# A change to a kernel

A Trainium2 kernel in raw Bass. Each change is traced through the code before it is run; then its result is given, and at the end why.

## The inputs

From the reference program:

~~~python
D_MODEL = 1024
BATCH = 1
SEQ = 1024
DEPTH = 1
DEC_BATCH = 8
DEC_SEQ = 4
PAST_LEN = 1024
PAGE_SIZE = 128
HEAD_DIM = 64
N_HEADS_A = D_MODEL // HEAD_DIM
D_ATTN = N_HEADS_A * HEAD_DIM
DILATED_BRANCHES = ((128, 1), (512, 4), (2048, 16))
MAX_WINDOW = max(w for w, _ in DILATED_BRANCHES)
BLK = 128
ATTN_SCALE = HEAD_DIM ** -0.5
N_BUCKETS = 32
MAX_EXACT = N_BUCKETS // 2
MAX_DISTANCE = MAX_WINDOW
SSM_HEAD_DIM = 64
N_HEADS_S = D_MODEL // SSM_HEAD_DIM
D_SSM = N_HEADS_S * SSM_HEAD_DIM
SSM_GROUPS = 2
D_STATE = 128
CONV_WIDTH = 4
CONV_DIM = D_SSM + 2 * SSM_GROUPS * D_STATE
SSD_CHUNK = 128
D_MIX = D_ATTN + D_SSM
D_IN_PROJ = 3 * D_ATTN + D_SSM + CONV_DIM + N_HEADS_S
D_FF = 4 * D_MODEL
EPS = 1e-6
kernel_name = 'hymba_dilated_ssd_decoder_step'
_drawn_inputs = setup_inputs
def setup_inputs(seed: int = 0) -> dict:
    key = jax.random.key(seed)
    ks = jax.random.split(key, 24)
    nrm = jax.random.normal
    win_buf = min(MAX_WINDOW, PAST_LEN)
    def gain(k, n):
        return 1.0 + 0.05 * nrm(k, (DEPTH, n), jnp.float32)
    dt0 = jnp.exp(jax.random.uniform(ks[12], (DEPTH, N_HEADS_S), jnp.float32, math.log(1e-3), math.log(1e-1)))
    return {
        'x_prompt': nrm(ks[0], (BATCH, SEQ, D_MODEL), jnp.float32),
        'x_sample': nrm(ks[1], (DEC_BATCH, DEC_SEQ, D_MODEL), jnp.float32),
        'cache_attn_k': nrm(ks[2], (DEPTH, DEC_BATCH, win_buf, N_HEADS_A, HEAD_DIM), jnp.float32),
        'cache_attn_v': nrm(ks[3], (DEPTH, DEC_BATCH, win_buf, N_HEADS_A, HEAD_DIM), jnp.float32),
        'state_conv': nrm(ks[4], (DEPTH, DEC_BATCH, CONV_WIDTH - 1, CONV_DIM), jnp.float32),
        'state_ssm': 0.1 * nrm(ks[5], (DEPTH, DEC_BATCH, N_HEADS_S, SSM_HEAD_DIM, D_STATE), jnp.float32),
        'norm_mix': gain(ks[6], D_MODEL),
        'w_in': nrm(ks[7], (DEPTH, D_MODEL, D_IN_PROJ), jnp.float32) * D_MODEL ** -0.5,
        'q_norm': gain(ks[8], HEAD_DIM),
        'k_norm': gain(ks[9], HEAD_DIM),
        'rel_bias': 0.5 * nrm(ks[10], (N_BUCKETS, N_HEADS_A), jnp.float32),
        'conv_w': nrm(ks[11], (DEPTH, CONV_WIDTH, CONV_DIM), jnp.float32) * CONV_WIDTH ** -0.5,
        'conv_b': 0.01 * nrm(ks[13], (DEPTH, CONV_DIM), jnp.float32),
        'dt_bias': dt0 + jnp.log(-jnp.expm1(-dt0)),
        'a_log': jnp.log(jax.random.uniform(ks[14], (DEPTH, N_HEADS_S), jnp.float32, 1.0, 16.0)),
        'd_skip': 1.0 + 0.1 * nrm(ks[15], (DEPTH, N_HEADS_S), jnp.float32),
        'ssm_norm': gain(ks[16], D_SSM),
        'w_out': nrm(ks[17], (DEPTH, D_MIX, D_MODEL), jnp.float32) * D_MIX ** -0.5,
        'norm_ffn': gain(ks[18], D_MODEL),
        'w_up': nrm(ks[19], (DEPTH, D_MODEL, D_FF), jnp.float32) * D_MODEL ** -0.5,
        'w_down': nrm(ks[20], (DEPTH, D_FF, D_MODEL), jnp.float32) * D_FF ** -0.5,
    }
def setup_inputs(seed=0):
    import zlib
    import numpy as np
    out = dict(_drawn_inputs(seed))
    spreads = {}
    factors = {'q_norm': 8.0, 'conv_b': 2.808}
    for name, (base, spread) in spreads.items():
        noise = np.random.default_rng([zlib.crc32(name.encode()), seed]).standard_normal(out[name].shape)
        drawn = base * np.exp(spread * noise) if base else spread * noise
        out[name] = jnp.asarray(drawn.astype(out[name].dtype))
    for name, factor in factors.items():
        out[name] = (out[name] * factor).astype(out[name].dtype)
    return out
~~~

## The kernel

This version passes the check below. Parts that the changes do not touch are left out, as marked.

~~~python
import math
from contextlib import ExitStack
from dataclasses import dataclass
import numpy as np
import concourse.bass as bass
from concourse import mybir
from concourse.alu_op_type import AluOpType as ALU
ACT = mybir.ActivationFunctionType
F32 = mybir.dt.float32
F32R = mybir.dt.float32r
AX = mybir.AxisListType.X
P = 128
D = 1024
KD = D // P
SEQ = 1024
NT = SEQ // P
NB_DEC, T_DEC = 8, 4
NS = NB_DEC * T_DEC
NTOK = SEQ + NS
# ... lines 20 to 22 left out
NH = D // HD
# ... lines 24 to 28 left out
EPS = 1e-6
# ... lines 30 to 52 left out
C_IDENT, C_UPPER, C_LOWER, C_ONES, C_HEADONE = 0, P, 2 * P, 3 * P, 4 * P
# ... lines 54 to 59 left out
def shape_constants():
# ... lines 61 to 63 left out
    c[:, C_UPPER:C_UPPER + P] = r[:, None] <= r[None, :]
    c[:, C_LOWER:C_LOWER + P] = r[:, None] > r[None, :]
    c[:, C_ONES:C_ONES + P] = 1.0
# ... lines 67 to 78 left out
def distance_constants():
# ... lines 80 to 82 left out
    top = max(w for w, _ in BRANCHES)
# ... lines 84 to 100 left out
        self.part, self.retired, self.unprimed = None, [], []
# ... lines 102 to 117 left out
        self.part = Part(primed)
# ... lines 119 to 130 left out
    def c(self, start, width, rows=P):
        return self.const[0:rows, start:start + width]
# ... lines 133 to 148 left out
class Ring:
    def __init__(self, kit, mem):
        def sb(n, d=F32):
            return mem.enter_context(kit.nc.sbuf_tensor(n, [P, 2, D], d))
# ... lines 153 to 204 left out
def project(kit, block, opened, small, ring, x_hi, x_lo, x_rinv, neg_a):
# ... lines 206 to 210 left out
    with ExitStack() as mem:
        def sb(n, s, d=F32):
            return mem.enter_context(nc.sbuf_tensor(n, s, d))
# ... lines 214 to 223 left out
        sq, rinv, outs = sb("proj_sq", [P, NTOK]), sb("proj_rinv", [P, NTOK]), sb("proj_out", [P, 2, NTOK])
# ... lines 225 to 258 left out
        def _(sp):
# ... lines 260 to 310 left out
        def _(pool):
# ... lines 312 to 324 left out
            def split_sq(t):
# ... lines 326 to 328 left out
                pool.tensor_tensor(sq_lo[:], sq[:], sq_hi[:].bitcast(F32), ALU.subtract).then_inc(sq_split, 1)
# ... lines 330 to 365 left out
        def _(pe):
# ... lines 367 to 412 left out
            for g, (c, w) in enumerate(GROUPS):
                if g == 2:
                    pe.wait_ge(x_floored, 1)
                mm = pe.matmul(ssq[g % 2][:, 0:w], kit.c(C_ONES, P), x_sums[:, c:c + w], start=True, stop=True)
                if g == 1:
                    for t in range(NTT):
                        rows = rows_of(t)
                        mm = pe.matmul(ssq[1][0:rows, RT + t:RT + t + 1], x_sums[:, t * P:t * P + rows],
                                       kit.c(C_ONES, 1), start=True, stop=True)
# ... lines 422 to 457 left out
        def _(act):
# ... lines 459 to 464 left out
            for k in range(KD):
# ... lines 466 to 470 left out
                act.activation((sq, out)[k % 2][:] if k else x_sums[:], x[:, k, :],
# ... lines 472 to 477 left out
            def square(t):
# ... lines 479 to 483 left out
                act.activation(sq[:], raw[:, t % 3, :], ACT.Square).then_inc(squared, 1)
# ... lines 485 to 505 left out
            for g, (c, w) in enumerate(GROUPS):
                act.wait_ge(x_floored, g + 1)
                act.activation(x_rinv[:, c:c + w], x_eps[:, c:c + w], ACT.Sqrt,
                               scale=1.0 / (EPS * HD)).then_inc(x_rooted, 1)
# ... lines 510 to 562 left out
        def _(dve):
# ... lines 564 to 566 left out
            for k in range(KD):
# ... lines 568 to 574 left out
                if k >= 1:
# ... lines 576 to 578 left out
                    dve.tensor_tensor(x_sums[:], x_sums[:], (sq, out)[k % 2][:], ALU.add).then_inc(x_added, 1)
# ... lines 580 to 583 left out
            for g, (c, w) in enumerate(GROUPS):
                dve.wait_ge(x_summed, g + 1)
                if g == 1:
                    dve.tensor_scalar(rtok[:, 0:NT], ssq[1][:, RT:RT + NT], 1.0 / D, EPS, ALU.mult, ALU.add)
                    dve.tensor_scalar(rtok[0:NS, NT:NTT], ssq[1][0:NS, RT + NT:RT + NTT], 1.0 / D, EPS, ALU.mult, ALU.add)
                dve.tensor_scalar(x_eps[:, c:c + w], ssq[g % 2][:, 0:w], EPS * HD / D, EPS * EPS * HD,
# ... lines 590 to 669 left out
def weave(kit, block, opened, v_copied, store_rest, opening, ring, x_hi, x_lo, x_rinv, neg_a):
# ... lines 671 to 682 left out
    def width(n):
        _, g, b = piece[n]
        return P * (HALF - max(b - HALF * g, 0))
    def pe_cost(n):
# ... lines 687 to 691 left out
        return t + sum(0.117 * (qt + 1) for _, qt in score.get(n, ()))
# ... lines 693 to 717 left out
    for n in busy:
        if n in piece:
            busy[n] += 0.16 + 0.00104 * width(n)
        busy[n] += sum(0.18 + 0.134 * (qt + 1) for _, qt in score.get(n, ()))
# ... lines 722 to 724 left out
    evict_at, tap_at, tanh_at, gate_at, store_at = ({} for _ in range(5))
# ... lines 726 to 740 left out
    with ExitStack() as mem:
        def sb(n, s, d=F32):
            return mem.enter_context(nc.sbuf_tensor(n, s, d))
# ... lines 744 to 784 left out
        def _(sp):
# ... lines 786 to 826 left out
        def _(pool):
# ... lines 828 to 849 left out
            pool.tensor_tensor(dta[:], opening.dt[:], neg_a[:].unsqueeze(1).broadcast_to([P, NT, NH]),
# ... lines 851 to 870 left out
        def _(pe):
# ... lines 872 to 949 left out
            for i, m in enumerate((C_UPPER, C_LOWER, C_ONES)):
                pe.matmul(pv_ps[:, i * P:(i + 1) * P], kit.c(m, P), steps, start=True, stop=True)
            pe.matmul(pv_ps[:, 3 * P:4 * P], steps, kit.c(C_UPPER, P), start=True, stop=True).then_inc(opening.sums_made, 1)
# ... lines 953 to 965 left out
        def _(dve):
# ... lines 967 to 1084 left out
        def _(act):
# ... lines 1086 to 1233 left out
class Opening:
    def __init__(self, kit, mem):
        def sb(n, s):
            return mem.enter_context(kit.nc.sbuf_tensor(n, s, F32))
# ... lines 1238 to 1242 left out
WQ = HQ * HD
class Ahead:
    def __init__(self, kit, mem, sems):
        def sb(n, s):
            return mem.enter_context(kit.nc.sbuf_tensor(n, s, F32))
# ... lines 1248 to 1267 left out
                         dram["dt"][SEQ:NTOK, j * HQ:(j + 1) * HQ]).then_inc(self.loaded, 16)
KP = 2
NKT = VT + 1
NKEYS = FAR + DENSE + NS
class Mixed:
    pass
def mixers(kit, block, opening, woven, ahead, skip, y_all, y_sums):
    nc, dram = kit.nc, kit.dram
    R = NH * T_DEC
    NC = NT
    KB = NPAIR // KP
    VS = 3
    with ExitStack() as mem:
        def sb(n, s, d=F32):
            return mem.enter_context(nc.sbuf_tensor(n, s, d))
        def ps(n, w):
            return mem.enter_context(nc.psum_tensor(n, [P, w], F32))
        dt, cum, decays = opening.dt, opening.cum, opening.decays
        zT, b_tok = sb("ssd_z", [P, KD, P]), sb("ssd_btok", [P, 2 * P])
        q_all, bias, bias_new = sb("sa_q", [P, NPAIR, NS]), sb("sa_bias", [R, NKEYS]), sb("sa_biasnew", [R, T_DEC])
        low, den, rden = sb("sa_min", [R, 1]), sb("sa_den", [R, 1]), sb("sa_rden", [P, 1])
        xdt, grown_1, xbc_odd = sb("ssd_xdt", [P, D]), sb("ssd_grown1", [P, NH // 2, P]), sb("ssd_xbc1", [P, XBC_TILES, P])
# ... lines 1290 to 1296 stand in the diff
            pass
        v_lo, v_hi = sb("sa_vlo", [P, VT, D], F32R), sb("sa_vhi", [P, VS, D], F32R)
        state, new_stack = sb("ssd_state", [P, D]), sb("sa_vnew", [P, D], F32R)
        skipped, own = sb("ssd_skip", [P, KD, P]), sb("sa_own", [P, D])
        sq = sb("ssd_sq", [P, KD, P])
        o_tok = ahead.o_tok
        x_ps, in_ps, off_ps = (ps(f"ssd_{n}", 512) for n in ("xturn", "in", "off"))
# ... lines 1304 to 1309 stand in the diff
        (zeroed, x_turned, bcb_made, x_kept, xdt_made, xw_made, btok_kept, cb_masked,
         seg_low, seg_exp, mix_made, in_made, grown_exp, grown_made, skip_made, y_skipped,
         state_made, state_decayed, state_summed, gated, squared, sq_summed, normed, norm_kept, stored) = (
             kit.sems(f"ssd_{n}") for n in (
                 "zeroed", "xturned", "bcb", "xkept", "xdtdone", "xwdone", "btokkept",
                 "cbmasked", "seglow", "segexp", "mixdone", "indone", "grownexp", "growndone",
                 "skipdone", "yskipped", "stdone", "stdecayed", "stsummed", "gated", "squared",
                 "sqsummed", "normsum", "normkept", "stored"))
        k_loaded, v_loaded = kit.sems("sa_kloaded", KB), kit.sems("sa_vloaded", VT)
        common, new_loaded, q_loaded, placed, new_biased = (kit.sems(f"sa_{n}") for n in (
            "common", "newloaded", "qloaded", "placed", "newbias"))
        (k_used, biased, exped, inverted, spread, p_flipped, p_kept, p_split, v_cast, v_split, v_used, owned,
         gathered, o_kept) = (
            kit.sems(f"sa_{n}") for n in (
                "kused", "biased", "exped", "inverted", "spread", "pflipped", "pkept", "psplit", "vcast",
                "vsplit", "vused", "owned", "gathered", "okept"))
        mixed.state_made = state_made
        mixed.k_used, mixed.in_made, mixed.mix_made = k_used, in_made, mix_made
        mixed.state_summed, mixed.y_skipped, mixed.gated = state_summed, y_skipped, gated
        mixed.normed, mixed.norm_kept, mixed.v_used, mixed.owned, mixed.o_kept = normed, norm_kept, v_used, owned, o_kept
        mixed.stored, mixed.skip_made, mixed.v_split, mixed.gathered = stored, skip_made, v_split, gathered
        mixed.t_ps = t_ps
        mixed.scores, mixed.chunks, mixed.values = KB * NB_DEC, NC, VT * NB_DEC
        def heads(ap):
            return ap.rearrange("p (h c) -> p h c", c=HD)
        def per_head(ap, w=HD):
            return ap.unsqueeze(2).broadcast_to([P, ap.shape[1], w])
        def half(g):
            return slice(g * 512, (g + 1) * 512)
        @block.sync
        def _(sp):
            def load_chunk(n):
                j, cols = n % 2, slice(n * P, (n + 1) * P)
                if n >= 2:
                    sp.wait_ge(x_turned, 2 * (n - 1))
                    sp.wait_ge(bcb_made, n - 1)
                    sp.wait_ge(skip_made, n - 1)
                if n >= 3:
                    sp.wait_ge(grown_made, 2 * (n - 2))
                sp.dma_start(xbc[j][:], dram["xbc"][:, cols].rearrange("(f p) t -> p f t", p=P)).then_inc(loaded[j], 16)
            def load_z(n):
                if n:
                    sp.wait_ge(gated, n)
                sp.dma_start(zT[:], dram["z"][:, n * P:(n + 1) * P].rearrange("(f p) t -> p f t", p=P)
                             ).then_inc(z_loaded, 16)
            def load_rows(n):
                if n >= 2:
                    sp.wait_ge(in_made, 2 * (n - 1))
                sp.dma_start(mixm[n % 2][:].rearrange("p h t -> p (h t)"),
                             dram["cum_rows"][n * NH:(n + 1) * NH, :].rearrange("h t -> (h t)").partition_broadcast(P)
                             ).then_inc(rows_loaded[n % 2], 16)
            def load_k(b):
                for u in range(KB):
# ... lines 1363 to 1378 left out
                             qk[:, NPAIR + u * KP:NPAIR + (u + 1) * KP, SEQ:NTOK]).then_inc(q_loaded, 16)
            load_k(0)
            sp.wait_ge(kit.skewed, 16 * 2 * T_DEC)
            sp.dma_start(bias[:, 0:NKEY], dram["bias_sample"]).then_inc(common, 16)
            sp.wait_ge(opening.rows_stored, 16)
            sp.wait_ge(woven.biased, NT * NH)
            sp.wait_ge(woven.flipped, TICKS * NH)
            sp.wait_ge(woven.feat_stored, woven.xbc_stores)
            load_rows(0)
            load_chunk(0)
            sp.wait_ge(woven.multiplied, TICKS * NH)
            load_v(0)
            woven.store_last(sp)
            for i in range(3):
                sp.dma_start(own[i * NS:(i + 1) * NS, :], dram["v"][SEQ:NTOK, :]).then_inc(new_loaded, 16)
            load_rows(1)
            sp.wait_ge(woven.ring.made, woven.dense)
            load_chunk(1)
            sp.wait_ge(woven.feat_stored, woven.stores)
            load_z(0)
            sp.wait_ge(woven.tail_stored, 16)
# ... lines 1400 to 1413 stand in the diff
                    ahead.load(sp, dram)
            sp.wait_ge(state_summed, 2 * NC)
            sp.dma_start(dram["ssm_p"], state[:]).then_inc(stored, 16)
            sp.wait_ge(stored, 16)
        @block.tensor
        def _(pe):
            def sample_scores(b, u):
                if u == 0:
                    pe.wait_ge(placed, 2 * (b + 1))
                    if b:
                        pe.wait_ge(owned, b)
                    else:
                        pe.wait_ge(q_loaded, 16 * (KB + 1))
                pe.wait_ge(k_loaded[u], 16 * (b + 1))
                for c, w in ((0, 512), (512, NKEYS - 512)):
                    for i in range(KP):
                        f = u * KP + i
                        mm = pe.matmul(s_ps[i * R:(i + 1) * R, c:c + w], q_diag[:, f, :], kT[:, u, i, c:c + w],
                                       start=(f < KP), stop=(f >= NPAIR - KP))
                mm.then_inc(k_used, 1)
            def sample_turn(b):
# ... lines 1435 to 1461 left out
            def sample_new_values(b):
                for c in (0, 512):
                    pe.matmul(s_ps[0:R, c:c + 512], p_new[:], new_stack[:, c:c + 512], start=False, stop=False)
            def sample_gather(b):
                pe.wait_ge(owned, b + 1)
                for j in range(QUARTERS):
                    mm = pe.matmul(t_ps[j * NS:(j + 1) * NS, 0:WQ], kit.c(C_SEL + NS - (b + 1) * T_DEC, NS),
                                   own[:, j * WQ:(j + 1) * WQ], start=True, stop=True)
                mm.then_inc(gathered, 1)
            def turn_out():
                pe.wait_ge(o_kept, NB_DEC)
                for half in range(2):
                    mm = pe.transpose(t_ps[:, WQ + half * P:WQ + (half + 1) * P], o_tok[:, half * P:(half + 1) * P], kit.c(C_IDENT, P))
                mm.then_inc(gathered, 1)
            def turn_x(n, g):
                if g == 0:
                    pe.wait_ge(loaded[n % 2], 16 * (n // 2 + 1))
                if 2 * n + g:
                    pe.wait_ge(x_kept, 2 * n + g)
                for f in range(4):
                    mm = pe.transpose(x_ps[:, f * P:(f + 1) * P], xbc[n % 2][:, 4 * g + f, :], kit.c(C_IDENT, P))
                mm.then_inc(x_turned, 1)
# ... lines 1484 to 1490 stand in the diff
                mm.then_inc(normed, 1)
            def states(n, g):
                if 2 * n + g:
                    pe.wait_ge(state_summed, 2 * n + g)
                if g == 0:
                    pe.wait_ge(xw_made, n + 1)
                    pe.wait_ge(btok_kept, n + 1)
                pe.matmul(off_ps[:], b_tok[:, g * P:(g + 1) * P], xw[:, half(g)], start=True,
                          stop=True).then_inc(state_made, 1)
            def inner(n, g):
                if g == 0:
                    pe.wait_ge(x_kept, 2 * n + 2)
                if n:
                    pe.wait_ge(y_skipped, 2 * n + g - 1)
                    pe.wait_ge(grown_made, 2 * n + g - 1)
                    pe.wait_ge(state_summed, 2 * n + g - 1)
                for f in range(4):
                    if f % 2 == 0:
                        pe.wait_ge(mix_made, 4 * n + 2 * g + f // 2 + 1)
                    def out(r):
                        return y_ps[g][r * HD:(r + 1) * HD, f * P:(f + 1) * P]
                    def cols(r):
                        return slice((8 * g + 2 * f + r) * HD, (8 * g + 2 * f + r + 1) * HD)
                    for r in range(2):
                        mm = pe.matmul(out(r), xdt[:, cols(r)], mixm[n % 2][:, 8 * g + 2 * f + r, :], start=True, stop=(n == 0))
                    if n:
                        for r in range(2):
                            mm = pe.matmul(out(r), state[:, cols(r)], grown[g][:, 2 * f + r, :], start=False, stop=True)
                mm.then_inc(in_made, 1)
            def chunk_start(n):
                j = n % 2
# ... lines 1522 to 1528 stand in the diff
                    pe.transpose(misc_ps[:, g * P:(g + 1) * P], xbc[j][:, KD + g, :], kit.c(C_IDENT, P))
                for g in range(2):
                    mm = pe.matmul(misc_ps[:, (2 + g) * P:(3 + g) * P], xbc[j][:, KD + g, :],
                                   xbc[j][:, KD + 2 + g, :], start=True, stop=True)
                mm.then_inc(bcb_made, 1)
            pe.wait_ge(woven.biased, NT * NH)
            for u in range(KB):
                sample_scores(0, u)
            pe.wait_ge(woven.lo_kept, TICKS * NH)
            pe.wait_ge(woven.evicted, 3 * woven.tiles)
            pe.wait_ge(woven.o_split, 2 * NH)
            turn_x(0, 0)
            turn_x(0, 1)
            chunk_start(0)
# ... lines 1543 to 1559 stand in the diff
                    inner(n, 0)
                    states(n, 1)
                    inner(n, 1)
                sample_values(n, 0)
                if n == 0:
                    chunk_start(n + 1)
                sample_values(n, 1)
                if n + 1 < NC:
                    turn_x(n + 1, 0)
                sample_values(n, 2)
                if n == 0:
                    pe.wait_ge(zeroed, 5)
                    pe.wait_ge(v_cast, VS + 1)
                    pe.wait_ge(v_split, VS + 1)
                sample_new_values(n)
                if n + 1 < NC:
                    turn_x(n + 1, 1)
                if n:
                    norm_sums(n - 1)
                sample_values(n, 3)
                sample_values(n, 4)
            mixed.pe_tail = sample_gather, turn_out, norm_sums
        @block.gpsimd
        def _(pool):
# ... lines 1584 to 1601 left out
            def weigh_x(n):
# ... lines 1603 to 1605 left out
                pool.tensor_tensor(heads(xw[:]), heads(xdt[:]), per_head(decays[:, 1, n, :]), ALU.mult).then_inc(xw_made, 1)
            def skip_x(n):
# ... lines 1608 to 1610 left out
                pool.tensor_tensor(skipped[:], xbc[n % 2][:, 0:KD, :],
                                   skip[:].unsqueeze(2).broadcast_to([P, KD, P]), ALU.mult).then_inc(skip_made, 1)
            def sum_squares(n):
                by_group = sq[:].rearrange("p (g f) t -> p g f t", g=2)
# ... lines 1615 to 1618 left out
            def grow(n, g):
                pool.wait_ge(grown_exp, 2 * n + g - 1)
                pool.wait_ge(loaded[n % 2], 16 * (n // 2 + 1))
                pool.tensor_tensor(grown[g][:], grown[g][:],
                                   xbc[n % 2][:, KD + 2 + g, :].unsqueeze(1).broadcast_to([P, NH // 2, P]),
                                   ALU.mult).then_inc(grown_made, 1)
            def decay(n, g):
                pool.wait_ge(in_made, 2 * n + g + 1)
                pool.wait_ge(state_summed, 2 * n + g - 1)
# ... lines 1628 to 1651 left out
            for n in range(NC):
# ... lines 1653 to 1655 left out
                if n + 1 < NC:
# ... lines 1657 to 1660 left out
                if n + 1 < NC:
# ... lines 1662 to 1670 left out
        def _(act):
# ... lines 1672 to 1689 left out
            def keep_b(n):
                act.wait_ge(bcb_made, n + 1)
                if n:
                    act.wait_ge(state_made, 2 * n)
                act.activation(b_tok[:], misc_ps[:, 0:2 * P], ACT.Copy).then_inc(btok_kept, 1)
# ... lines 1695 to 1710 left out
            def exponent(b):
                act.wait_ge(biased, 2 * b + 2)
                act.activation(probs[:, NKEYS:].rearrange("p (s k) -> p s k", s=2),
                               probs[:, NKEYS - NS:NKEYS].unsqueeze(1).broadcast_to([R, 2, NS]), ACT.Exp, bias=low[:],
# ... lines 1715 to 1718 left out
            def square(n):
# ... lines 1720 to 1723 left out
                act.activation(sq[:], y_all[:, :, n * P:(n + 1) * P], ACT.Square).then_inc(squared, 1)
# ... lines 1725 to 1735 left out
            for n in range(NC):
# ... lines 1737 to 1742 left out
                if n + 1 < NC:
                    grow_exp(n + 1, 0)
                    segment_next(n + 1, 0)
                    segment_next(n + 1, 1)
                if n:
                    exponent(n)
                    square(n - 1)
                    keep_probs(n)
                spread_den(n)
                if n + 1 < NC:
                    keep_b(n + 1)
                    cast_v(n, 3)
                    cast_v(n, 4)
                    grow_exp(n + 1, 1)
                    segment_next(n + 1, 2)
                    segment_next(n + 1, 3)
            mixed.act_tail = square, cast_v
        @block.vector
        def _(dve):
            def mix(n, q):
                m = mixm[n % 2][:, 4 * q:4 * q + 4, :]
                dve.wait_ge(seg_exp, 4 * n + q + 1)
                dve.wait_ge(cb_masked, n + 1)
# ... lines 1766 to 1776 stand in the diff
            def add_skip(n, g):
                dve.wait_ge(in_made, 2 * n + g + 1)
                dve.wait_ge(skip_made, n + 1)
                dve.tensor_tensor(y_chunk(n, g), y_ps[g][:].rearrange("p (f t) -> p f t", f=4),
                                  skipped[:, 4 * g:4 * g + 4, :], ALU.add).then_inc(y_skipped, 1)
            def gate(n):
                dve.wait_ge(y_skipped, 2 * n + 2)
                yt = y_all[:, :, n * P:(n + 1) * P]
                dve.wait_ge(z_loaded, 16 * (n + 1))
                dve.tensor_tensor(yt, yt, zT[:], ALU.mult).then_inc(gated, 1)
            def weigh(n, g):
                dve.wait_ge(x_turned, 2 * n + g + 1)
                if n and g == 0:
                    dve.wait_ge(xw_made, n)
                    dve.wait_ge(in_made, 2 * n)
                dve.tensor_tensor(heads(xdt[:, half(g)]), heads(x_ps[:]), per_head(dt[:, n, 8 * g:8 * g + 8]),
                                  ALU.mult).then_inc(x_kept, 1)
            def add_state(n, g):
                dve.wait_ge(state_made, 2 * n + g + 1)
                if n == 0:
                    if g == 0:
                        dve.wait_ge(woven.tail_stored, 16)
                        for j in range(2):
                            dve.wait_ge(woven.mix_stored[j], 16 * NPAIR)
                    dve.tensor_copy(state[:, half(g)], off_ps[:]).then_inc(state_summed, 1)
                    return
                dve.wait_ge(state_decayed, 2 * n + g - 1)
                dve.tensor_tensor(state[:, half(g)], state[:, half(g)], off_ps[:], ALU.add).then_inc(state_summed, 1)
            def keep_norm(n):
                dve.wait_ge(normed, n + 1)
                part = y_sums[:, :, n * P:(n + 1) * P]
                dve.tensor_scalar(part, misc_ps[:, 0:2 * P].rearrange("p (g t) -> p g t", g=2), 2.0 / D, EPS,
                                  ALU.mult, ALU.add).then_inc(norm_kept, 1)
            def softmax_min(b):
                dve.wait_ge(k_used, KB * (b + 1))
                dve.wait_ge(new_biased, b + 1)
                if b:
                    dve.wait_ge(p_flipped, b)
                kit.settle(dve)
                dve.tensor_tensor(probs[:, 0:NKEYS], s_ps[R:2 * R, 0:NKEYS], bias[:], ALU.add).then_inc(biased, 1)
                dve.wait_ge(biased, 2 * b + 1)
                dve.tensor_tensor_reduce(out=probs[:, 0:NKEYS], in0=s_ps[0:R, 0:NKEYS], in1=probs[:, 0:NKEYS], scale=1.0,
                                         scalar=3e38, op0=ALU.add, op1=ALU.min, accum_out=low[:]).then_inc(biased, 1)
            def invert(b):
                dve.wait_ge(exped, 2 * b + 2)
                dve.reciprocal(rden[0:R, :], den[:]).then_inc(inverted, 1)
            def split_probs(b):
                dve.wait_ge(p_kept, 2 * b + 2)
                dve.tensor_tensor(p_turned[:, :, R:2 * R], t_ps[:, 0:VT * R].rearrange("p (t r) -> p t r", t=VT),
                                  p_turned[:, :, 0:R].bitcast(F32), ALU.subtract).then_inc(p_split, 1)
                dve.tensor_tensor(p_new[2 * NS:3 * NS, :], t_ps[2 * NS:3 * NS, VT * R:NKT * R],
                                  p_new[2 * NS:3 * NS, :].bitcast(F32), ALU.subtract).then_inc(p_split, 1)
            def split_v(b, t):
                u = VT * b + t
                dve.wait_ge(v_cast, u + 1 if u < VS else u + 2)
                dve.tensor_tensor(v_lo[:, t, :], v[:, t, :], v_hi[:, u % VS, :].bitcast(F32),
# ... lines 1833 to 1837 left out
            def keep_own(b):
                dve.wait_ge(v_used, VT * (b + 1))
                if b:
                    dve.wait_ge(gathered, b)
                dve.wait_ge(spread, b + 1)
                dve.scalar_tensor_tensor(out=own[:], in0=s_ps[:], scalar=rden[:], in1=kit.c(C_DIAG, D), op0=ALU.mult,
                                         op1=ALU.mult).then_inc(owned, 1)
            def keep_out(b):
                dve.wait_ge(gathered, b + 1)
                if b:
                    dve.wait_ge(o_kept, b)
                    dve.tensor_tensor(o_tok[:], o_tok[:], t_ps[:, 0:WQ], ALU.add).then_inc(o_kept, 1)
                else:
                    dve.tensor_copy(o_tok[:], t_ps[:, 0:WQ]).then_inc(o_kept, 1)
            softmax_min(0)
            weigh(0, 0)
            weigh(0, 1)
            mask_cb(0)
            mix(0, 0)
            mix(0, 1)
            split_probs(0)
            mix(0, 2)
            mix(0, 3)
            for n in range(NC):
# ... lines 1862 to 1878 stand in the diff
                    invert(0)
                    split_v(0, 0)
                    add_state(0, 1)
                    split_v(0, 1)
                    add_skip(0, 0)
                    split_v(0, 2)
                    add_skip(0, 1)
                    split_new()
                if n + 1 < NC:
                    mask_cb(n + 1)
                    split_v(n, 3)
# ... lines 1890 to 1900 stand in the diff
    nc, dram = kit.nc, kit.dram
    sums, sq = y_sums[:, 0, :], y_sums[:, 1, :]
    QS = KD * KD
    PIECES = [7 + KD * (i // 3) + (0, 3, 6)[i % 3] for i in range(2 * NB_DEC)]
    OFF_AT = {q: i // 2 for i, q in enumerate(PIECES) if i % 2 == 0}
    STATE_AT = {q: i // 2 for i, q in enumerate(PIECES) if i % 2 == 1}
    INVERT_AT = {8 + 2 * i: i for i in range(8)}
    SCALE_AT = {25 + 4 * k: k for k in range(KD)}
    TURN_AT = 54
    with ExitStack() as mem:
        def sb(n, s, d=F32):
            return mem.enter_context(nc.sbuf_tensor(n, s, d))
        w_raw, stage, xbc, zT, dt = ahead.w_raw, ahead.stage, ahead.xbc, ahead.zT, ahead.dt
        with ExitStack() as early:
            def sb(n, s, d=F32):
                return early.enter_context(nc.sbuf_tensor(n, s, d))
            state = sb("ss_state", [P, 3, D])
            x_tok, xdt, xw = sb("ss_x", [P, WQ]), sb("ss_xdt", [P, WQ]), sb("ss_xw", [P, WQ])
        def sb(n, s, d=F32):
            return mem.enter_context(nc.sbuf_tensor(n, s, d))
        sb("ff_gap", [P, 25344 // 4])
# ... lines 1922 to 1927 left out
        kit.m_at = nc.sbuf_base
# ... lines 1929 to 1931 left out
        with ExitStack() as early:
            def sb(n, s, d=F32):
                return early.enter_context(nc.sbuf_tensor(n, s, d))
            sq_s, b_tok, cb = sb("ys_sq", [P, KD, NS]), sb("ss_btok", [P, P]), sb("ss_cb", [P, NS])
            b_own, mixm = sb("ss_bown", [P, 2, P]), sb("ss_m", [P, HQ, NS])
        with nc.psum_tensor("ff_ps", [P, 8 * 512], F32) as ff_ps:
            pass
        acc_a = mem.enter_context(nc.psum_tensor("wo_psa", [P, 3 * 512], F32))
        with ExitStack() as early:
            in_ps, off_ps = (early.enter_context(nc.psum_tensor(f"ss_{n}", [P, D], F32)) for n in ("in", "off"))
            misc_ps = early.enter_context(nc.psum_tensor("ss_misc", [P, 512], F32))
# ... lines 1943 to 1957 left out
        (dta_made, x_turned, bc_made, sums_made, kept, cb_masked, steps_made, seg_made, seg_exp, mix_made, xdt_made,
# ... lines 1959 to 1993 left out
        first, outer, inner = (blocks[0][:], spare[0]), (blocks[1][:], spare[1]), (blocks[2][:], edge[1][:])
# ... lines 1995 to 2000 left out
        def per_head(ap, rows, w=HD, n=NH):
            return ap.unsqueeze(2).broadcast_to([rows, n, w])
# ... lines 2003 to 2052 left out
        def square_at(o):
            if o < STAT_TILES:
                return sq if o else sums
            return x_raw[2 if o < KD - 1 else 6][:, 1, 2:4, :].rearrange("p k t -> p (k t)")
        @block.gpsimd
        def _(pool):
# ... lines 2059 to 2099 left out
        def _(sp):
# ... lines 2101 to 2223 left out
        def _(pe):
# ... lines 2225 to 2239 left out
            def carried(b):
# ... lines 2241 to 2244 left out
                for j in range(QUARTERS):
                    mm = pe.matmul(off_ps[quarter(j), 0:WQ], c_own[:, b % 2, j // 2, :],
                                   state[:, b % 3, j * WQ:(j + 1) * WQ], start=(b == 0), stop=(b == NB_DEC - 1))
                mm.then_inc(off_made, 1)
            def grown(b, second):
# ... lines 2250 to 2257 left out
                for j in (second, 2 + second):
                    mm = pe.matmul(in_ps[:, j * WQ:(j + 1) * WQ], b_own[quarter(j), b % 2, :], xw[quarter(j), :],
# ... lines 2260 to 2264 left out
            pe.wait_ge(mixed.state_summed, 2 * mixed.chunks)
# ... lines 2266 to 2275 left out
            pe.wait_ge(mixed.norm_kept, mixed.chunks)
# ... lines 2277 to 2283 left out
            for j in range(QUARTERS):
                pe.matmul(misc_ps[quarter(j), 0:P], xbc[:, KD + j // 2, :], kit.c(C_IDENT, P), start=True, stop=True)
            for j in range(QUARTERS):
                mm = pe.matmul(misc_ps[quarter(j), P:P + NS], xbc[:, KD + j // 2, :], xbc[:, KD + 2 + j // 2, :],
# ... lines 2288 to 2290 left out
            for s, m in enumerate((C_UPPER_S, C_LOWER_S)):
                for j in range(QUARTERS):
                    mm = pe.matmul(off_ps[quarter(j), 512 + s * HQ:512 + (s + 1) * HQ], kit.c(m, NS, NS),
# ... lines 2294 to 2296 left out
            for j in range(QUARTERS):
                mm = pe.matmul(off_ps[quarter(j), 0:HQ * NS], kit.c(C_LOWER_S, NS, NS),
                               steps[:, j * HQ:(j + 1) * HQ, :].rearrange("p h t -> p (h t)"), start=True, stop=True)
            mm.then_inc(seg_made, 1)
            pe.matmul(in_ps[:, TOTAL:TOTAL + NB_DEC * NH], kit.c(C_ONES, P, NS), dta_own[:].rearrange("p b h -> p (b h)"),
                      start=True, stop=True).then_inc(total_made, 1)
            for q in range(QS):
# ... lines 2304 to 2307 left out
                if q == KD:
                    pe.wait_ge(mix_made, 1)
# ... lines 2310 to 2322 left out
                if q == TURN_AT:
                    pe.wait_ge(finish, 3)
                    for half in range(2):
                        mm = pe.transpose(misc_ps[:, half * P:(half + 1) * P], y[:, half * P:(half + 1) * P], kit.c(C_IDENT, P))
# ... lines 2327 to 2362 left out
            for g in range(2):
                mm = pe.matmul(ys_ps[:, g * NS:(g + 1) * NS], kit.c(C_ONES, P), sq_s[:, g * (KD // 2), :], start=True, stop=True)
# ... lines 2365 to 2462 left out
        def _(act):
# ... lines 2464 to 2469 left out
            act.wait_ge(mixed.mix_made, 4 * mixed.chunks)
# ... lines 2471 to 2490 left out
            act.activation(decays[:].rearrange("p s h -> p (s h)"), off_ps[:, 512:512 + 2 * HQ], ACT.Exp).then_inc(kept, 1)
            act.wait_ge(seg_made, 1)
            act.activation(mixm[:].rearrange("p h t -> p (h t)"), off_ps[:, 0:HQ * NS], ACT.Exp).then_inc(seg_exp, 1)
            act.wait_ge(bc_made, 1)
            act.activation(b_tok[:], misc_ps[:, 0:P], ACT.Copy).then_inc(kept, 1)
# ... lines 2496 to 2555 left out
            def square_block(i, n):
                src = (corner, inner[i % 2], outer[i % 2], first[i % 2])[n]
# ... lines 2558 to 2604 left out
            cast_operand(3, 3, 4, edge[0][:].unsqueeze(1))
# ... lines 2606 to 2609 left out
            cast_operand(5, 3, 4, edge[1][:].unsqueeze(1))
# ... lines 2611 to 2617 left out
            cast_operand(6, 3, 4, edge[0][:].unsqueeze(1))
# ... lines 2619 to 2668 left out
        def _(dve):
# ... lines 2670 to 2686 left out
            def own_rows(b):
# ... lines 2688 to 2691 left out
                dve.tensor_tensor(c_own[:, b % 2], xbc[:, KD + 2:KD + 4, :],
                                  kit.c(C_BMASK + b * NS, NS).unsqueeze(1).broadcast_to([P, 2, NS]), ALU.mult)
                dve.tensor_tensor(b_own[:, b % 2, :], b_tok[:], kit.c(C_BROW + b, 1).broadcast_to([P, P]),
# ... lines 2695 to 2713 left out
            keep_own, gate, keep_out, keep_norm, split_v = mixed.dve_tail
# ... lines 2715 to 2720 left out
            keep_own(last)
# ... lines 2722 to 2736 left out
            dve.tensor_tensor(steps[:], kit.c(C_UPPER_S, NS, NS).unsqueeze(1).broadcast_to([NS, NH, NS]),
                              per_head(dta[:], NS, NS), ALU.mult).then_inc(steps_made, 1)
            dve.tensor_tensor(dta_own[:], dta[:].unsqueeze(1).broadcast_to([NS, NB_DEC, NH]),
# ... lines 2740 to 2744 left out
            dve.tensor_tensor(cb[:], misc_ps[:, P:P + NS], kit.c(C_UPPER_S, NS), ALU.mult).then_inc(cb_masked, 1)
            dve.wait_ge(cb_masked, 1)
            dve.wait_ge(seg_exp, 1)
            dve.tensor_tensor(mixm[:], mixm[:], cb[:].unsqueeze(1).broadcast_to([P, HQ, NS]), ALU.mult).then_inc(mix_made, 1)
            dve.wait_ge(xdt_made, 1)
            dve.tensor_tensor(quarter_heads(xw[:]), quarter_heads(xdt[:]), per_head(decays[:, 1, :], P, HD, HQ),
                              ALU.mult).then_inc(xw_made, 1)
            own_rows(0)
            for q in range(KD - 1, QS):
                if q % KD == KD - 1 and q < QS - 1:
                    evict(q // KD)
                if q == KD:
                    dve.wait_ge(in_made, 1)
                    dve.tensor_copy(y[:], in_ps[:, 0:WQ]).then_inc(in_kept, 1)
                    dve.tensor_tensor(skipped[:], xbc[:, 0:KD, :], skip[:].unsqueeze(2).broadcast_to([P, KD, NS]),
# ... lines 2760 to 2771 left out
                if q == max(STATE_AT):
                    dve.wait_ge(off_made, NB_DEC)
                    dve.wait_ge(in_made, 1)
                    dve.tensor_tensor(quarter_heads(xdt[:]), quarter_heads(off_ps[:, 0:WQ]), per_head(decays[:, 0, :], P, HD, HQ),
# ... lines 2776 to 2779 left out
                if q == TURN_AT:
                    dve.wait_ge(y_turned, 1)
                    for half in range(2):
                        mv = dve.tensor_tensor(yT[:, half:KD:2, :], misc_ps[:, half * P:(half + 1) * P].rearrange("p (j t) -> p j t", j=QUARTERS),
# ... lines 2784 to 2797 left out
            dve.tensor_scalar(root_s[:].rearrange("p g t -> p (g t)"), ys_ps[:, 0:2 * NS], 2.0 / D, EPS, ALU.mult,
# ... lines 2799 to 2822 left out
            def keep_scale(half):
                dve.wait_ge(stat_made, half + 1)
                dve.tensor_scalar(two(x_scale[:, part(half)]), product(X_AT), D * EPS, None, ALU.add).then_inc(stat_kept, 1)
# ... lines 2826 to 2844 left out
            def mix_second(k0, k1):
                dve.wait_ge(s_lo, 2)
                dve.wait_ge(scaled, KH + k1)
                late = edge[1][:].unsqueeze(1) if k1 == KH else h[:, KH + k0:KH + k1, part(1)]
# ... lines 2849 to 2853 left out
            def mix_fourth(k0, k1):
                late = edge[0][:].unsqueeze(1) if k1 == KH else h[:, KH + k0:KH + k1, part(0)]
# ... lines 2856 to 2894 left out
            def merge_seventh(i):
# ... lines 2896 to 2900 left out
                dve.tensor_tensor(two(inner[i % 2]), product(Y_AT[i % 2]), two(first[i % 2]), ALU.add).then_inc(merged, 1)
                dve.wait_ge(p_kept, 2 * i + 2)
                dve.wait_ge(merged, 5 * i + 2)
                dve.tensor_tensor(inner[i % 2], inner[i % 2], fifth, ALU.add).then_inc(merged, 1)
# ... lines 2905 to 2911 left out
            def relu(i, n):
                out, half = ((corner, 0), (inner[i % 2], 1), (outer[i % 2], 1), (first[i % 2], 0))[n]
# ... lines 2914 to 2940 left out
            def take_sums(half):
                dve.wait_ge(stat_made, half + 3)
                dve.scalar_tensor_tensor(out=two(rq[:, part(half)]), in0=product(Y_AT[1]), scalar=D * EPS, in1=two(x_scale[:, part(half)]),
# ... lines 2944 to 3026 left out
            split_operand(11, 3, 3, 4, edge[0][:].unsqueeze(1))
# ... lines 3028 to 3031 left out
            split_operand(13, 5, 3, 4, edge[1][:].unsqueeze(1))
# ... lines 3033 to 3036 left out
            split_operand(15, 6, 3, 4, edge[0][:].unsqueeze(1))
# ... lines 3038 to 3117 left out
def build(nc, dram):
    with ExitStack() as stack:
        kit = Kit(nc, stack, dram)
# ... lines 3121 to 3123 left out
        kit.scan_at = nc.sbuf_base
# ... lines 3125 to 3140 left out
        y_sums = stack.enter_context(nc.sbuf_tensor("y_sums", [P, 2, NTOK], F32))
        kit.low_at = nc.sbuf_base
# ... lines 3143 to 3225 left out
~~~

## The check

Each version is built for the chip and then run in the instruction-level simulator with its race detector on. The run must end, and the outputs must be finite and agree with the reference within bounds. A version can fail by a data race, a semaphore race, a deadlock, NaN or inf, wrong values, a read of memory that it has not written, or a refusal by the build. The simulator fills memory that was never written with NaN and refuses most reads of bytes that still belong to an earlier tile. The race detector takes semaphore waits and drains, with what follows from them, as order. Queue order serves between TensorE's matmuls and transposes, except in the row-tile case below; on another engine it does not order a compute instruction's write after an earlier compute instruction's read, whatever the distance. It also counts as data races, when nothing orders them, two engines on one PSUM bank and 32-partition quadrant, reads included; two matmuls from different row tiles of one tiling mode into one bank and quadrant; and two Pool instructions in which different Q7 cores both read or both write the same 16 partitions, the cores being counted from each operand's start partition. A wait on an engine's compute instruction covers its earlier compute instructions. Most reads of SBUF or PSUM bytes last written under another tensor's name are refused, padding included.

## Change 1, to the kernel above

~~~diff
--- before.py
+++ after.py
@@ -1290,7 +1290,7 @@
         p_new, p_turned = sb("sa_pnew", [P, R], F32R), sb("sa_pT", [P, VT, 2 * R], F32R)
         probs, _ = sb("sa_p", [R, NKEYS + 2 * NS]), sb("sa_gap", [P, 152])
         kT, q_diag = sb("sa_k", [P, KB, KP, NKEYS]), sb("sa_qdiag", [P, NPAIR, R])
-        grown_0, cb, xw = sb("ssd_grown0", [P, NH // 2, P]), sb("ssd_cb", [P, 2, P]), sb("ssd_xw", [P, D])
+        grown_0, _, xw = sb("ssd_grown0", [P, NH // 2, P]), sb("ssd_gap", [P, 2, P]), sb("ssd_xw", [P, D])
         mixm_even, xbc_even, mixm_odd = sb("ssd_m0", [P, NH, P]), sb("ssd_xbc0", [P, XBC_TILES, P]), sb("ssd_m1", [P, NH, P])
         mixm, xbc, grown = (mixm_even, mixm_odd), (xbc_even, xbc_odd), (grown_0, grown_1)
         with nc.sbuf_tensor("sa_v", [P, VT, D], F32) as v:
@@ -1304,6 +1304,7 @@
         s_ps = ps("sa_s", 1024)
         misc_ps, in_odd_ps, t_ps = ps("ssd_misc", 512), ps("ssd_in1", 512), ps("sa_t", 512)
         y_ps = in_ps, in_odd_ps
+        cb = misc_ps[:, 2 * P:4 * P].rearrange("p (g t) -> p g t", g=2)
         mixed = Mixed()
         loaded, rows_loaded = kit.sems("ssd_loaded", 2), kit.sems("ssd_rows", 2)
         z_loaded = kit.sems("ssd_zloaded")
@@ -1400,14 +1401,13 @@
             for j in range(2):
                 sp.wait_ge(woven.mix_stored[j], 16 * NPAIR)
             for n in range(NC):
-                if n >= 1 and n + 1 < NC:
-                    load_rows(n + 1)
                 if n + 1 < NC:
                     load_k(n + 1)
                 if n:
                     load_z(n)
                 if n + 2 < NC:
                     load_chunk(n + 2)
+                    load_rows(n + 2)
                 if n + 1 < NC:
                     load_v(n + 1)
                 if n == NC - 2:
@@ -1484,7 +1484,6 @@
             def norm_sums(n):
                 pe.wait_ge(sq_summed, 2 * (n + 1))
                 pe.wait_ge(btok_kept, min(n + 3, NC))
-                pe.wait_ge(cb_masked, min(n + 3, NC))
                 for g in range(2):
                     mm = pe.matmul(misc_ps[:, g * P:(g + 1) * P], kit.c(C_ONES, P), sq[:, 4 * g, :],
                                    start=True, stop=True)
@@ -1522,7 +1521,7 @@
                 pe.wait_ge(loaded[j], 16 * (n // 2 + 1))
                 if n >= 1:
                     pe.wait_ge(btok_kept, n)
-                    pe.wait_ge(cb_masked, n)
+                    pe.wait_ge(mix_made, 4 * n)
                 if n >= 3:
                     pe.wait_ge(norm_kept, n - 2)
                 for g in range(2):
@@ -1543,17 +1542,17 @@
             sample_turn(0)
             for n in range(NC):
                 if n:
+                    inner(n, 0)
                     sample_scores(n, 0)
                     sample_scores(n, 1)
                     sample_gather(n - 1)
                     sample_scores(n, 2)
                     sample_scores(n, 3)
-                    inner(n, 0)
                     states(n, 0)
+                    inner(n, 1)
                     if n + 1 < NC:
                         chunk_start(n + 1)
                     sample_turn(n)
-                    inner(n, 1)
                     states(n, 1)
                 else:
                     states(n, 0)
@@ -1766,11 +1765,8 @@
                 dve.tensor_tensor(m, m, cb[:, q // 2, :].unsqueeze(1).broadcast_to([P, 4, P]),
                                   ALU.mult).then_inc(mix_made, 1)
             def mask_cb(n):
-                dve.wait_ge(btok_kept, n + 1)
-                if n:
-                    dve.wait_ge(mix_made, 4 * n)
-                dve.tensor_tensor(cb[:], misc_ps[:, 2 * P:4 * P].rearrange("p (g t) -> p g t", g=2),
-                                  kit.c(C_UPPER, P).unsqueeze(1).broadcast_to([P, 2, P]),
+                dve.wait_ge(bcb_made, n + 1)
+                dve.tensor_tensor(cb, cb, kit.c(C_UPPER, P).unsqueeze(1).broadcast_to([P, 2, P]),
                                   ALU.mult).then_inc(cb_masked, 1)
             def y_chunk(n, g):
                 return y_all[:, 4 * g:4 * g + 4, n * P:(n + 1) * P]
@@ -1862,17 +1858,17 @@
                 if n:
                     mix(n, 2)
                     mix(n, 3)
+                    add_skip(n, 0)
                     split_v(n, 0)
                     split_v(n, 1)
                     gate(n - 1)
                     softmax_min(n)
                     keep_out(n - 1)
-                    add_skip(n, 0)
                     add_state(n, 0)
+                    add_skip(n, 1)
                     invert(n)
                     split_v(n, 2)
                     split_probs(n)
-                    add_skip(n, 1)
                     add_state(n, 1)
                 else:
                     add_state(0, 0)
@@ -1890,11 +1886,11 @@
                     weigh(n + 1, 0)
                     split_v(n, 4)
                     weigh(n + 1, 1)
-                    keep_own(n)
                     mix(n + 1, 0)
                     mix(n + 1, 1)
                     if n:
                         keep_norm(n - 1)
+                    keep_own(n)
             mixed.dve_tail = keep_own, gate, keep_out, keep_norm, split_v
     return mixed
 def outward(kit, block, mixed, ahead, spent, neg_a, skip, gain, gain_ffn, h, y_sums):
~~~

### Trace

1. The hunks in order.
   - Allocation: `cb` in SBUF becomes the unnamed `ssd_gap`, with the same size, so no address shifts.
   - PSUM: `cb = misc_ps[:, 2 * P:4 * P]`, columns 256 to 511 of `ssd_misc`. That tensor is 512 fp32, one 2 KiB bank.
   - SP: `load_rows(n + 2)` now follows `load_chunk(n + 2)`. It replaces `load_rows(n + 1)` at the top of the trip.
   - `norm_sums`: the wait on `cb_masked` goes.
   - `chunk_start`: the wait on `cb_masked, n` becomes `mix_made, 4 * n`.
   - PE loop: `inner(n, 0)` goes first, and `inner(n, 1)` precedes `chunk_start(n + 1)`.
   - `mask_cb`: waits only on `bcb_made, n + 1` and works in place in PSUM. Its waits on `btok_kept` and `mix_made` go.
   - DVE loop: `add_skip` moves earlier, and `keep_own` moves after `mix(n + 1, 1)` and `keep_norm(n - 1)`.

2. SP hunk. Are the same rows loaded once each? `load_rows(0)` and `load_rows(1)` are in the prologue. Trips 0 to 5 load rows 2 to 7 (NC = 8), where earlier trips 1 to 6 did. The guard `sp.wait_ge(in_made, 2 * (n - 1))` becomes in_made >= 2 for rows 2, in trip 0. `inner(0, 0)` and `inner(0, 1)` supply that without needing `load_v(1)` or anything SP issues later in the trip. In trip 3, rows 5 need in_made >= 8, supplied by `inner(3, 1)`, which needs K for b = 3 only through PE order (loaded in trip 2). No cycle appears.

3. PE order. `inner(n, 0)` at the top needs mix_made 4n+1 and 4n+2, which DVE issues as `mix(n, 0)` and `mix(n, 1)` in trip n-1, ahead of `keep_own(n-1)`. It also needs y_skipped and state_summed at 2n-1, met in trip n-1. `inner(n, 1)` needs mix_made 4n+4 from `mix(n, 2)` and `mix(n, 3)`, the first DVE work of trip n. Both precede everything in that trip that depends on later PE work. `chunk_start(n + 1)` waits for mix_made 4(n+1), the same increments. These waits are satisfiable.

4. DVE order. For n = 3, `keep_norm(2)` waits normed 3, from `norm_sums(2)` in PE trip 3 after `turn_x(4, 1)`. `turn_x(4, 1)` needs x_kept 9, from `weigh(4, 0)`, earlier on DVE. `sample_values(3, 3)` and `(3, 4)` come after `norm_sums(2)` on PE and need splits issued earlier on DVE. `keep_own(3)` needs v_used 20 and is last, so the move makes no cycle. `sample_scores(4, 0)` waits owned 4, from the end of DVE trip 3, which `inner(4, 0)` ahead of it does not block.

5. The state halves. `states(n, 0)` stands before `inner(n, 1)`. Could `add_state(n, 0)` overwrite what `inner(n, 1)` reads? It writes `state[:, half(0)]`, columns 0 to 511. `inner(n, 1)` reads heads 8 to 15, columns 512 to 1023. That is disjoint. `add_skip(n, 1)` still waits in_made 2n+2.

6. Operands of the new `cb`. `mask_cb` takes one PSUM input and one SBUF constant, writing fp32 to PSUM. `mix` takes `m` in SBUF and `cb` in PSUM. The Trainium skill's PSUM page lets VectorE read and write fp32 in PSUM with at most one PSUM tensor input, so both are legal. `bcb_made` guarantees columns 256 to 511 were written by the matmuls first.

7. Values. `norm_sums` starts groups with `start=True` in columns 0 to 255 while `cb` may be live in 256 to 511. `start` clears the written bits over the bank, not the data, and no later matmul accumulates onto `cb`. So values would survive by that rule.

8. The removed `btok_kept` wait in `mask_cb`. ScalarE reads the same bank in `act.activation(b_tok[:], misc_ps[:, 0:2 * P], ACT.Copy)`. Formerly `mask_cb(n)` waited for that copy. What orders them now? `keep_b(n)` waits bcb_made n+1 and, for n > 0, state_made 2n. `mask_cb(n)` waits bcb_made n+1, and DVE has before it passed `add_state(n - 1, 1)`, which waits state_made 2n. Both engines are released by the same PE events.

9. Could another semaphore put `keep_b(n + 1)` before `mask_cb(n + 1)`? On ScalarE, `keep_b(n + 1)` is followed by `cast_v(n, 3)`. DVE's `split_v(n, 3)`, which depends on that cast, stands after `mask_cb(n + 1)`. Before `mask_cb(n + 1)` stands `split_v(n, 2)`, waiting v_cast u+2 for u >= 3. The offset of one beyond u+1 looks like an extra cast, which agrees with PE's `v_cast, VS + 1`; that cast's line is left out. On that reading it is the cast of (n, 2), not of (n, 3). `split_probs` waits `p_kept`, and `keep_probs(n)` stands before `keep_b`. In the other direction, `keep_b` has no wait on `cb_masked`, and `spread_den(n)` is not shown in full. Its evident need is `inverted`, incremented before `mask_cb(n + 1)`. So no printed line orders the two. Different columns do not help: the bank and all four quadrants coincide.

10. A second pair is independent of that count: the TensorE writes of `norm_sums(n - 1)` against `mix(n + 1, 0)`. Take n = 3. PE passes `turn_x(4, 1)` on x_kept 9, then `norm_sums(2)` waits sq_summed 6 and btok_kept min(5, 8) = 5. It writes `misc_ps[:, 0:256]`. DVE meanwhile issues `weigh(4, 1)`, `mix(4, 0)` and `mix(4, 1)`, each mix reading `cb` in `misc_ps[:, 256:512]`. `mix(4, 0)` waits seg_exp 17 and cb_masked 5; neither comes from `norm_sums(2)`. The wait on `normed` is in `keep_norm(2)`, after both mixes.

11. Does `norm_sums(2)` wait for those mixes? Its own waits are on Pool's sums of the squares of chunk 2 and on `keep_b(4)`. The most PE has heard from DVE by then is x_kept 9, which covers `weigh(4, 0)` and earlier work only. `mix_made` 17 and 18 are first awaited in `inner(4, 0)`, next trip. So neither side waits, from n = 1 on. In the old version `mix` read `cb` in SBUF, where the pair did not meet.

12. The reuse of `cb` by `chunk_start` is closed by `pe.wait_ge(mix_made, 4 * n)`. That line covers the next chunk but not the norm sums.

13. Weighing. Legality, deadlock and values close on printed lines. At least two bank-sharing pairs are left unordered: ScalarE's `keep_b` against DVE's `mask_cb`, earliest at chunk 0 or 1, and TensorE's `norm_sums(n - 1)` against DVE's `mix(n + 1, 0)`. The Trainium skill's PSUM page says that two engines on one bank and quadrant collide even at disjoint columns, reads included. The check counts this as a data race, so the forecast is a data race on `ssd_misc`, with the `keep_b` pair met first.

Verdict before the run: it fails with a data race (chance of passing: 4 in 100).

### Result

The version failed with a data race.

~~~text
PsumBankConflict: PSUM bank conflict (core 0): Activation READ(ssd_misc) and the earlier DVE WRITE(ssd_misc) both use PSUM bank 5, partitions 0-31, and nothing orders them: the earlier instruction is DVE instruction #881 and engine Activation is only synchronized with DVE instructions through #879.
Prior Instruction I-13313 : DVE TensorTensor wait:S[ssd_bcb0]>=1 out=[dt.float32@ssd_misc_set+256:[[512, 128], [1, 256]]] in=[dt.float32@ssd_misc_set+256:[[512, 128], [1, 256]], dt.float32@const_set+128:[[2052, 128], [0, 2], [1, 128]]] op=AluOpType.mult  update:S[ssd_cbmasked0]++1
Current Instruction I-12816 : ACT Activation wait:S[ssd_bcb0]>=1 out=[dt.float32@ssd_btok_set:[[256, 128], [1, 256]]] in=[dt.float32@ssd_misc_set:[[512, 128], [1, 256]], 0, 1, 0] func=ActivationFunctionType.Copy  update:S[ssd_btokkept0]++1
~~~

## Trying a fix

Steps 8 and 9 found this: DVE #881 is chunk 0's `mask_cb`, and the Activation is `keep_b(0)`; both wait only on `ssd_bcb0` >= 1. `mask_cb` needs `btok_kept` again. Steps 10 and 11 found the second open pair, so `norm_sums` must wait for the mixes queued before `keep_norm`.

~~~diff
--- before.py
+++ after.py
@@ -1485,4 +1485,5 @@
                 pe.wait_ge(sq_summed, 2 * (n + 1))
                 pe.wait_ge(btok_kept, min(n + 3, NC))
+                pe.wait_ge(mix_made, min(4 * n + 10, 4 * NC))
                 for g in range(2):
                     mm = pe.matmul(misc_ps[:, g * P:(g + 1) * P], kit.c(C_ONES, P), sq[:, 4 * g, :],
@@ -1766,5 +1767,5 @@
                                   ALU.mult).then_inc(mix_made, 1)
             def mask_cb(n):
-                dve.wait_ge(bcb_made, n + 1)
+                dve.wait_ge(btok_kept, n + 1)
                 dve.tensor_tensor(cb, cb, kit.c(C_UPPER, P).unsqueeze(1).broadcast_to([P, 2, P]),
                                   ALU.mult).then_inc(cb_masked, 1)
~~~

`btok_kept` puts `keep_b` before the mask. Count 4n + 10 covers `mix(n + 2, 1)`; the later two mixes of that chunk follow `keep_norm(n)`, which waits for `normed`. The awaited mixes need `turn_x` of both halves, already ahead on TensorE, so printed lines show no cycle. The risk is a left-out Pool or ScalarE step behind `seg_exp`, or another left-out user of this bank. A pass is likely. Chance of passing: 82 in 100.

The patched version passed the check.

The pass confirms that the two waits together leave no race or deadlock in the check; neither was run alone, nor the patched version on a chip. The patch cures the fault and keeps `cb` in PSUM. It gives up the overlap of `mask_cb` with `keep_b`, and of the norm sums with the mixes before `keep_norm`. "`norm_sums` must wait" is too strong: sums in a bank that `cb` does not share would need no such wait.

## Why change 1 failed

The deciding rule is that two engines may not use one PSUM bank and 32-partition quadrant unordered, reads included; the check states it, and so does the Trainium skill's PSUM page. Before the change, the `btok_kept` wait ordered the first pair, and `cb` in SBUF kept the mixes off this bank.

On a chip. By that page the hardware does not arbitrate. Overlapping accesses raise `PSUM_COLLISION`, mostly spoil the read and mostly drop a ScalarE or VectorE write unless it collides only with a read. A chip is therefore harmed whenever the two overlap in time (not run).

The trace in hindsight. The forecast was right. Steps 8 and 9 decided it, and step 13 ranked the `keep_b` pair first. The result settles that pair at chunk 0; later chunks were not reached.

Step 9's reading of `v_cast` ("looks like an extra cast") rested on left-out lines, and so did its remark on `spread_den`; chunk 0 needs neither.

The second pair, steps 10 and 11, was not reported in any run. Its numbers recount: sq_summed 6, btok_kept 5, seg_exp 17, cb_masked 5. The patched version closes it: `norm_sums(2)` waits for mix_made 18, which covers `mix(4, 0)` and `mix(4, 1)`.

To carry over. When a tensor moves from SBUF into a PSUM bank already in use, list every access by any engine to that bank in the same 32-partition quadrants, at whatever columns. For each pair on two different engines, find the waits that order it, directly or through other waits, and keep or add one where none does. A shared wait on the producer does not order two consumers.
